# Retention output projection: Strassen operand sums kept as fp32 copies (T1 in SBUF, two quarters through DRAM scratch) and products accumulated in PSUM

A Trainium2 kernel in Tile, reviewed for correctness before it was run.

## The reference

~~~python
import math
import jax
import jax.numpy as jnp
from jax import lax
import numpy as np
D_MODEL = 1024
BATCH = 1
SEQ = 512
DEPTH = 1
DEC_BATCH = 1
DEC_SEQ = 256
PAST_LEN = 128
N_META = 16
NORM_EPS = 1e-6
SSM_WIDTH = D_MODEL // 2
SSM_GROUP = 16
SSM_GROUPS = SSM_WIDTH // SSM_GROUP
SSM_STATE = 64
SSM_DT_MIN = 1e-3
SSM_DT_MAX = 1e-1
RET_HEADS = 4
RET_QK_DIM = 128
RET_V_DIM = 2 * RET_QK_DIM
RET_QK_WIDTH = RET_HEADS * RET_QK_DIM
RET_V_WIDTH = RET_HEADS * RET_V_DIM
RET_CHUNK = 128
ROPE_BASE = 10000.0
D_FF = ((-(-8 * D_MODEL // 3) + 255) // 256) * 256
IN_SPLITS = (SSM_WIDTH, RET_QK_WIDTH, RET_QK_WIDTH, RET_V_WIDTH, RET_V_WIDTH, D_MODEL, D_MODEL)
IN_WIDTH = sum(IN_SPLITS)
IN_SPLIT_POINTS = tuple(sum(IN_SPLITS[:i + 1]) for i in range(len(IN_SPLITS) - 1))
kernel_name = "hybrid_s5_retention_encoder"
def _rmsnorm(x, g):
    xf = x.astype(jnp.float32)
    return xf * lax.rsqrt(jnp.mean(xf * xf, axis=-1, keepdims=True) + NORM_EPS) * g.astype(jnp.float32)
def _rope(x, pos):
    half = x.shape[-1] // 2
    inv = ROPE_BASE ** (-jnp.arange(half, dtype=jnp.float32) / half)
    ang = pos[:, None] * inv[None, :]
    cos = jnp.cos(ang)[None, :, None, :]
    sin = jnp.sin(ang)[None, :, None, :]
    x1, x2 = x[..., :half], x[..., half:]
    return jnp.concatenate([x1 * cos - x2 * sin, x1 * sin + x2 * cos], axis=-1)
def _cplx_scan_combine(e1, e2):
    a1r, a1i, b1r, b1i = e1
    a2r, a2i, b2r, b2i = e2
    return (a1r * a2r - a1i * a2i,
            a1r * a2i + a1i * a2r,
            a2r * b1r - a2i * b1i + b2r,
            a2r * b1i + a2i * b1r + b2i)
def _s5_branch(u, lam_re, lam_im, log_step, b_re, b_im, c_re, c_im, d_skip):
    f32 = jnp.float32
    bsz, seq_len, _ = u.shape
    ug = u.astype(f32).reshape(bsz, seq_len, SSM_GROUPS, SSM_GROUP)
    y = ug * d_skip.astype(f32).reshape(SSM_GROUPS, SSM_GROUP)
    a_shape = (1, seq_len, SSM_GROUPS, SSM_STATE)
    for direction in range(2):
        lr = lam_re[direction].astype(f32)
        li = lam_im[direction].astype(f32)
        dt = jnp.exp(log_step[direction].astype(f32))[:, None]
        mag = jnp.exp(lr * dt)
        ab_re = mag * jnp.cos(li * dt)
        ab_im = mag * jnp.sin(li * dt)
        den = lr * lr + li * li
        nr = ab_re - 1.0
        coef_re = (nr * lr + ab_im * li) / den
        coef_im = (ab_im * lr - nr * li) / den
        br = b_re[direction].astype(f32)
        bi = b_im[direction].astype(f32)
        bb_re = coef_re[..., None] * br - coef_im[..., None] * bi
        bb_im = coef_re[..., None] * bi + coef_im[..., None] * br
        bu_re = jnp.einsum('blgh,gph->blgp', ug, bb_re)
        bu_im = jnp.einsum('blgh,gph->blgp', ug, bb_im)
        a_re = jnp.broadcast_to(ab_re, a_shape)
        a_im = jnp.broadcast_to(ab_im, a_shape)
        _, _, s_re, s_im = lax.associative_scan(
            _cplx_scan_combine, (a_re, a_im, bu_re, bu_im), reverse=(direction == 1), axis=1)
        y = (y + jnp.einsum('blgp,ghp->blgh', s_re, c_re[direction].astype(f32))
             - jnp.einsum('blgp,ghp->blgh', s_im, c_im[direction].astype(f32)))
    return y.reshape(bsz, seq_len, SSM_WIDTH)
def _decay_matrix(log_gf, log_gb, n):
    i = jnp.arange(n)[:, None]
    j = jnp.arange(n)[None, :]
    df = jnp.maximum(i - j, 0).astype(jnp.float32)
    db = jnp.maximum(j - i, 0).astype(jnp.float32)
    return jnp.where(i >= j,
                     jnp.exp(log_gf[:, None, None] * df),
                     jnp.exp(log_gb[:, None, None] * db))
def _retention(q, k, v, log_gf, log_gb):
    bsz, seq_len = q.shape[:2]
    C = RET_CHUNK
    n_chunks = (seq_len - N_META) // C
    qm, km, vm = q[:, :N_META], k[:, :N_META], v[:, :N_META]
    def chunked(t):
        return t[:, N_META:].reshape(bsz, n_chunks, C, RET_HEADS, t.shape[-1])
    qr, kr, vr = chunked(q), chunked(k), chunked(v)
    s_real = jnp.einsum('bnchd,bnshd->bnhcs', qr, kr) * _decay_matrix(log_gf, log_gb, C)
    o_real = jnp.einsum('bnhcs,bnshe->bnche', s_real, vr)
    s_meta = jnp.einsum('bchd,bshd->bhcs', qm, km) * _decay_matrix(log_gf, log_gb, N_META)
    o_meta = jnp.einsum('bhcs,bshe->bche', s_meta, vm)
    pos_c = jnp.arange(C, dtype=jnp.float32)[:, None]
    pos_m = jnp.arange(N_META, dtype=jnp.float32)[:, None]
    xs = (jnp.moveaxis(qr, 1, 0), jnp.moveaxis(kr, 1, 0), jnp.moveaxis(vr, 1, 0))
    wq_f = jnp.exp(log_gf * (pos_c + 1.0))
    wk_f = jnp.exp(log_gf * (C - 1.0 - pos_c))
    carry_f = jnp.exp(log_gf * C)[None, :, None, None]
    state0 = jnp.einsum('bshd,bshe,sh->bhde', km, vm, jnp.exp(log_gf * (N_META - 1.0 - pos_m)))
    def fwd_step(state, chunk):
        qn, kn, vn = chunk
        out = jnp.einsum('bchd,bhde,ch->bche', qn, state, wq_f)
        state = carry_f * state + jnp.einsum('bshd,bshe,sh->bhde', kn, vn, wk_f)
        return state, out
    _, o_fwd = lax.scan(fwd_step, state0, xs)
    wq_b = jnp.exp(log_gb * (C - pos_c))
    wk_b = jnp.exp(log_gb * pos_c)
    carry_b = jnp.exp(log_gb * C)[None, :, None, None]
    def bwd_step(state, chunk):
        qn, kn, vn = chunk
        out = jnp.einsum('bchd,bhde,ch->bche', qn, state, wq_b)
        state = jnp.einsum('bshd,bshe,sh->bhde', kn, vn, wk_b) + carry_b * state
        return state, out
    state_meta, o_bwd = lax.scan(bwd_step, jnp.zeros_like(state0), xs, reverse=True)
    o_meta = o_meta + jnp.einsum('bchd,bhde,ch->bche', qm, state_meta,
                                 jnp.exp(log_gb * (N_META - pos_m)))
    o_real = o_real + jnp.moveaxis(o_fwd + o_bwd, 0, 1)
    return jnp.concatenate(
        [o_meta, o_real.reshape(bsz, n_chunks * C, RET_HEADS, RET_V_DIM)], axis=1)
def _encoder(x, meta_tokens, norm_mix_g, w_in, ssm_lam_re, ssm_lam_im, ssm_log_step,
             ssm_b_re, ssm_b_im, ssm_c_re, ssm_c_im, ssm_d, w_ssm_glu, ret_decay_logit,
             w_ret_out, w_out, norm_ffn_g, w_ffn_in, w_ffn_out, norm_final_g):
    f32 = jnp.float32
    bsz, seq, _ = x.shape
    seq_len = N_META + seq
    h = jnp.concatenate(
        [jnp.broadcast_to(meta_tokens.astype(f32)[None], (bsz, N_META, D_MODEL)), x.astype(f32)], axis=1)
    pos = jnp.arange(seq_len, dtype=f32)
    for layer in range(DEPTH):
        n1 = _rmsnorm(h, norm_mix_g[layer])
        proj = n1 @ w_in[layer].astype(f32)
        u, q, k, v, g_ret, gate_a, gate_b = jnp.split(proj, IN_SPLIT_POINTS, axis=-1)
        y_ssm = jax.nn.gelu(_s5_branch(u, ssm_lam_re[layer], ssm_lam_im[layer], ssm_log_step[layer],
                                       ssm_b_re[layer], ssm_b_im[layer], ssm_c_re[layer],
                                       ssm_c_im[layer], ssm_d[layer]))
        a_val, a_gate = jnp.split(y_ssm @ w_ssm_glu[layer].astype(f32), 2, axis=-1)
        branch_a = a_val * jax.nn.sigmoid(a_gate)
        q = _rope(q.reshape(bsz, seq_len, RET_HEADS, RET_QK_DIM), pos) * (RET_QK_DIM ** -0.5)
        k = _rope(k.reshape(bsz, seq_len, RET_HEADS, RET_QK_DIM), pos)
        v = v.reshape(bsz, seq_len, RET_HEADS, RET_V_DIM)
        log_g = jax.nn.log_sigmoid(ret_decay_logit[layer].astype(f32))
        o = _retention(q, k, v, log_g[0], log_g[1])
        o = o * lax.rsqrt(jnp.mean(o * o, axis=-1, keepdims=True) + NORM_EPS)
        o = o.reshape(bsz, seq_len, RET_V_WIDTH) * jax.nn.silu(g_ret)
        branch_b = o @ w_ret_out[layer].astype(f32)
        mixed = jax.nn.sigmoid(gate_a) * branch_a + jax.nn.sigmoid(gate_b) * branch_b
        h = h + mixed @ w_out[layer].astype(f32)
        n2 = _rmsnorm(h, norm_ffn_g[layer])
        ff_gate, ff_up = jnp.split(n2 @ w_ffn_in[layer].astype(f32), 2, axis=-1)
        h = h + (jax.nn.silu(ff_gate) * ff_up) @ w_ffn_out[layer].astype(f32)
    out = _rmsnorm(h, norm_final_g)
    return out[:, N_META:].astype(x.dtype)
def setup_inputs(seed: int = 0) -> dict:
    key = jax.random.key(seed)
    ks = jax.random.split(key, 24)
    f32 = jnp.float32
    def normal(k, shape):
        return jax.random.normal(k, shape, f32)
    def dense(k, fan_in, fan_out):
        return normal(k, (DEPTH, fan_in, fan_out)) * fan_in ** -0.5
    def gain(k, shape):
        return 1.0 + 0.02 * normal(k, shape)
    ssm_shape = (DEPTH, 2, SSM_GROUPS, SSM_STATE)
    b_shape = (DEPTH, 2, SSM_GROUPS, SSM_STATE, SSM_GROUP)
    c_shape = (DEPTH, 2, SSM_GROUPS, SSM_GROUP, SSM_STATE)
    n_idx = jnp.arange(SSM_STATE, dtype=f32)
    heads = jnp.arange(RET_HEADS, dtype=f32)
    decay_init = jnp.log(2.0 ** (5.0 + heads) - 1.0)
    return {
        "x_prompt": normal(ks[0], (BATCH, SEQ, D_MODEL)),
        "x_sample": normal(ks[1], (DEC_BATCH, DEC_SEQ, D_MODEL)),
        "meta_tokens": 0.5 * normal(ks[2], (N_META, D_MODEL)),
        "norm_mix_g": gain(ks[3], (DEPTH, D_MODEL)),
        "w_in": dense(ks[4], D_MODEL, IN_WIDTH),
        "ssm_lam_re": -0.5 + 0.01 * normal(ks[5], ssm_shape),
        "ssm_lam_im": jnp.pi * n_idx + 0.01 * normal(ks[6], ssm_shape),
        "ssm_log_step": jax.random.uniform(ks[7], (DEPTH, 2, SSM_GROUPS), f32,
                                           math.log(SSM_DT_MIN), math.log(SSM_DT_MAX)),
        "ssm_b_re": normal(ks[8], b_shape) * (2 * SSM_GROUP) ** -0.5,
        "ssm_b_im": normal(ks[9], b_shape) * (2 * SSM_GROUP) ** -0.5,
        "ssm_c_re": 0.5 * normal(ks[10], c_shape),
        "ssm_c_im": 0.5 * normal(ks[11], c_shape),
        "ssm_d": normal(ks[12], (DEPTH, SSM_WIDTH)),
        "w_ssm_glu": dense(ks[13], SSM_WIDTH, 2 * D_MODEL),
        "ret_decay_logit": decay_init + 0.01 * normal(ks[14], (DEPTH, 2, RET_HEADS)),
        "w_ret_out": dense(ks[15], RET_V_WIDTH, D_MODEL),
        "w_out": dense(ks[16], D_MODEL, D_MODEL),
        "norm_ffn_g": gain(ks[17], (DEPTH, D_MODEL)),
        "w_ffn_in": dense(ks[18], D_MODEL, 2 * D_FF),
        "w_ffn_out": dense(ks[19], D_FF, D_MODEL),
        "norm_final_g": gain(ks[20], (D_MODEL,)),
    }
def reference(x_prompt, x_sample, meta_tokens, norm_mix_g, w_in, ssm_lam_re, ssm_lam_im,
              ssm_log_step, ssm_b_re, ssm_b_im, ssm_c_re, ssm_c_im, ssm_d, w_ssm_glu,
              ret_decay_logit, w_ret_out, w_out, norm_ffn_g, w_ffn_in, w_ffn_out, norm_final_g):
    params = (meta_tokens, norm_mix_g, w_in, ssm_lam_re, ssm_lam_im, ssm_log_step,
              ssm_b_re, ssm_b_im, ssm_c_re, ssm_c_im, ssm_d, w_ssm_glu, ret_decay_logit,
              w_ret_out, w_out, norm_ffn_g, w_ffn_in, w_ffn_out, norm_final_g)
    y_prompt = _encoder(x_prompt, *params)
    y_sample = _encoder(x_sample, *params)
    return (y_prompt, y_sample)
_drawn_inputs = setup_inputs
def setup_inputs(seed=0):
    import zlib
    import numpy as np
    out = dict(_drawn_inputs(seed))
    spreads = {}
    factors = {'norm_mix_g': 3.965, 'ssm_lam_re': 8.0, 'norm_ffn_g': 4.087, 'norm_final_g': 2.958}
    for name, (base, spread) in spreads.items():
        noise = np.random.default_rng([zlib.crc32(name.encode()), seed]).standard_normal(out[name].shape)
        drawn = base * np.exp(spread * noise) if base else spread * noise
        out[name] = jnp.asarray(drawn.astype(out[name].dtype))
    for name, factor in factors.items():
        out[name] = (out[name] * factor).astype(out[name].dtype)
    return out
~~~

## The kernel before

This version passed the check below.

Parts that the change does not touch are left out, as marked.

~~~python
import math
from collections import deque
import concourse.bass as bass
import concourse.tile as tile
from concourse import mybir
from concourse.masks import make_identity
F32 = mybir.dt.float32
F32R = mybir.dt.float32r
I32 = mybir.dt.int32
AF = mybir.ActivationFunctionType
ALU = mybir.AluOpType
PSUM = bass.MemoryType.PSUM
DRAM = bass.MemoryType.DRAM
D = 1024
NM = 16
SP = 512
SS = 256
NT = SP + SS
NA = NT + NM
KT = D // 128
H = 4
DV = 256
G = 32
DFF = 2816
KF = DFF // 128
EPS = 1e-6
MAGIC = 12582912.0
QSCALE = 128 ** -0.5
SPILL = 10
WR = 3
WH = 6
EARLY = (1, 2)
AH = 6
WARM = 24
NPLAIN = 20
NC = 3
PV = ((1, 0, 1, 1), (0, 0, 0, 0), (0, 0, 1, 0), (0, 1, 1, 1))
ZR = (0, 1, 0, 1)
PL = {3: (1, 1, 0, 0), 5: (1, 1, 0, 0), 6: (0, 0, 0, 0)}
PLAN = (2, 0, 3, 0, 1, 1)
GE = ((1, 1, 0, 1), (1, 1, 1, 1), (1, 1, 1, 1), (1, 0, 1, 1))
CE = ((1, 0), (1, 1), (1, 0), (1, 1))
RS = ((1, 1, 1, 0), (1, 1, 1, 1), (1, 1, 0, 1), (1, 1, 1, 1))
DE = ((1, 1, 1, 1), (1, 1, 0, 1), (1, 1, 1, 1), (1, 1, 0, 1))
VLP = (0, 1, 2)
SEQ = 'B Z0 A D KS VM F V0 KL QD F C F F V1 F V2 KT S2 F F KU ST QL KR F F O2 S1 VL F Z2 F QU S0 O1 QR F DL Z1 QS F O0 F ZL'
HALF = 3.84
E_T = (0, 0.794)
R_T = (13, 0.997)
D_T = (15, 0.629)
X_T = (45, 1.361)
S_T = (12, 5.4)
T_FREE = 82.607
C_DT = 2.446
Y_T = (73, 3.91)
N0 = 11
def build(nc, tc, I, O):
    V = nc.vector
    A = nc.scalar
    P = nc.gpsimd
    T = nc.tensor
    def pool(name, bufs=1, side=None, space=None):
        kw = {}
        if space is not None:
            kw["space"] = space
        if side is not None:
            kw["side"] = side
        if space is not DRAM:
            kw["reuse_waits"] = "tile"
        return tc.tile_pool(name=name, bufs=bufs, **kw)
    def raw(t):
        return t.bitcast(F32)
    def mm3(out, l, r, start, stop):
# ... lines 74 to 90 left out
    MUL, ADD, SUB = ALU.mult, ALU.add, ALU.subtract
# ... lines 92 to 96 left out
    def leave(cm):
        ctx.remove(cm)
        cm.__exit__(None, None, None)
    dr = enter(pool("dr", space=DRAM))
    uscr = dr.tile([512, 8, 99], F32, name="uscr")
    yscr = dr.tile([512, 8, 97], F32, name="yscr")
    kdscr = dr.tile([G, 16, 15, 16], F32, name="kdscr")
    fbscr = dr.tile([G // 4, 128, 2, 4, 128], F32, name="fbscr")
    kqscr = dr.tile([2 * H, 128, NA], F32, name="kqscr")
    vscr = dr.tile([H, 128, 6, DV], F32, name="vscr")
    vmscr = dr.tile([H, 2 * NM, DV], F32, name="vmscr")
    zscr = dr.tile([H, 128, 6, DV], F32, name="zscr")
    tabscr = dr.tile([H, 128, 6, 256], F32, name="tabscr")
    gascr = dr.tile([KT, 128, NT], F32, name="gascr")
    gbscr = dr.tile([KT, 128, NT], F32, name="gbscr")
# ... lines 112 to 115 left out
    def pair():
        return pp.tile([128, 2, 512], F32, name="pair", tag="pair")
    def single():
        return p1.tile([128, 512], F32, name="single", tag="single")
    cp = enter(pool("cp"))
    ident = cp.tile([128, 128], F32, name="ident")
    make_identity(nc, ident)
    mhalf = cp.tile([128, 8], F32, name="mhalf")
    P.memset(mhalf, -0.5)
    zero8 = cp.tile([128, 8], F32, name="zero8")
# ... lines 126 to 129 left out
    def load(src, p=None):
        if p is None:
            r = wk.tile([128, 1024], F32, name="wraw", tag="wraw", bufs=WR)
        else:
            r = p.tile([128, 1024], F32, name="wrax", tag="wrax")
        nc.sync.dma_start(out=r, in_=src)
        return r
    def convert(x, eng=V, p=wk, bufs=WH, tag="w"):
        hi = p.tile([128, 512], F32R, name="whi", tag=tag + "hi", bufs=bufs)
        lo = p.tile([128, 512], F32R, name="wlo", tag=tag + "lo", bufs=bufs)
        act(hi, x, AF.Copy)
        tt(eng, lo, x, raw(hi), SUB)
        return hi, lo
    def whole(src, **kw):
        box = []
        def first():
            box.append(load(src))
            return convert(box[0][:, 0:512], **kw)
        return [first, lambda: convert(box[0][:, 512:1024], **kw)]
    class Ops:
        def __init__(self, src, ahead):
            self.src, self.q, self.ahead = src, deque(), ahead
        def fill(self, n):
            while len(self.q) < n:
                f = next(self.src, None)
                if f is None:
                    return
# ... lines 157 to 167 left out
    def fetch(*js):
        for j in js:
            if j < len(srcs) and j not in raws:
                raws[j] = load(srcs[j], w4 if j % 4 == 3 else None)
    def plain(j, eng=V):
# ... lines 173 to 188 left out
    def ret_unit(j):
        es = [(V, P)[b] for b in RS[(j - 44) // 2]]
        def pieces():
            g, u = raws[j], raws[j + 1]
            return g[:, 0:512], g[:, 512:1024], u[:, 0:512], u[:, 512:1024]
        def p1():
            fetch(j, j + 1)
            a11, a12, a21, a22 = pieces()
            w = convert(a11)
            tt(es[0], a21, a21, a22, ADD)
            tt(es[1], a11, a21, a11, SUB)
            return w
        def p2():
            a11, a12, a21, a22 = pieces()
            w = convert(a12)
            tt(es[2], a12, a12, a11, SUB)
            return w
        def p6():
            a11, a12, a21, a22 = pieces()
            w = convert(a11)
            tt(es[3], a11, a22, a11, SUB)
            return w
        def p7():
# ... lines 212 to 221 left out
    def pair_unit(i):
# ... lines 223 to 254 left out
        def p4():
            w = convert(pieces()[3])
            if i < 11:
                if i + 1 not in early_sums:
                    units[i + 1] = pair_unit(i + 1)
                early_sums[i + 1]()
# ... lines 261 to 269 left out
    def rstd_of(ss, width, p, n=1, parts=128):
        r = p.tile([128, n], F32, name="rstd", tag="rstd", bufs=4)
        v = p.tile([128, n], F32, name="rvar", tag="rvar", bufs=4)
        y = p.tile([128, n], F32, name="rtmp", tag="rtmp", bufs=4)
# ... lines 274 to 284 left out
    def rstd_from(part, ss, p, n=1):
        r, v, y = (p.tile([128, n], F32, name=m, tag=f"{m}{n}", bufs=3) for m in ("rstd", "rvar", "rtmp"))
        if n == 1:
            ts(P, v, ss, 1.0 / D, MUL, part, ADD)
        else:
            ts(P, v, ss, 1.0 / D, MUL)
            tt(P, v, v, part, ADD)
        tt(P, r, v, mhalf[:, 0:n], ALU.pow)
        if n == 1:
# ... lines 294 to 305 left out
    n1 = [n1p.tile([128, KT, n], F32R, name=f"n1{s}") for s, n in (("hi", NA + NM), ("lo", NA))]
    sp_cm = pool("sp", side="right")
    sp = enter(sp_cm)
    lgc = cp.tile([128, 8], F32, name="lgc")
    dcols = cp.tile([128, 6, 4], F32, name="dcols")
    carry = cp.tile([128, 4], F32, name="carry")
    wm = cp.tile([16, 4], F32, name="wm")
    prm = sp.tile([128, 3, G], F32, name="prm")
    Bb = sp.tile([128, 2, G, 16], F32, name="Bb")
    Cc = sp.tile([128, 2, G, 16], F32, name="Cc")
    pwE = sp.tile([128, 2, 8, G], F32, name="pwE")
    pwF = sp.tile([128, 2, 9, G], F32, name="pwF")
    Dg = sp.tile([48, 16, G], F32, name="Dg")
    dcol = sp.tile([48, G], F32, name="dcol")
    eye = sp.tile([48, 16], F32, name="eye")
    nb = [0]
    tp = []
    def tmp(n=G, dt=F32):
        nb[0] += 1
        return tp[-1].tile([128, n], dt, name=f"pt{nb[0]}", tag="pt", bufs=44 if tp[-1] is x0 else 12)
# ... lines 326 to 359 left out
    pw = sp.tile([128, 2, 9, G], F32, name="pw")
    sc = A8 = None
    def s5_params():
# ... lines 363 to 427 left out
        def powers():
            for st, n in ((1, 1), (2, 2), (4, 4)):
                ts_ = [x0.tile([128, 4, G], F32, name="pq", tag="pq", bufs=4)[:, :n] for _ in range(4)]
                ar = pw[:, 0, st:st + 1, :].to_broadcast([128, n, G])
                ai_ = pw[:, 1, st:st + 1, :].to_broadcast([128, n, G])
                xr, xi = pw[:, 0, 1:1 + n, :], pw[:, 1, 1:1 + n, :]
                for t, a, b in zip(ts_, (xr, xi, xr, xi), (ar, ai_, ai_, ar)):
                    tt(V, t, a, b, MUL)
                    yield
                tt(V, pw[:, 0, st + 1:st + 1 + n, :], ts_[0], ts_[1], SUB)
                yield
                tt(V, pw[:, 1, st + 1:st + 1 + n, :], ts_[2], ts_[3], ADD)
                yield
        bts = [x0.tile([128, G, 16], F32, name="bt", tag="bt", bufs=2) for _ in range(2)]
        def inputs():
            t1, t2, t3, t4, cr, ci, nr = (tmp() for _ in range(7))
            ai = pw[:, 1, 1, :]
            yield from chain(
                lambda: ts(V, nr, pw[:, 0, 1, :], -1.0, ADD),
                lambda: tt(V, t2, ai, li, MUL),
                lambda: tt(V, t3, ai, lr, MUL),
                lambda: tt(V, t1, nr, lr, MUL),
                lambda: tt(V, t4, nr, li, MUL),
                lambda: tt(V, t1, t1, t2, ADD),
                lambda: tt(V, t3, t3, t4, SUB),
                lambda: tt(V, cr, t1, den, MUL),
                lambda: tt(V, ci, t3, den, MUL))
            crb = cr[:, :, None].to_broadcast([128, G, 16])
            cib = ci[:, :, None].to_broadcast([128, G, 16])
# ... lines 457 to 487 left out
    gmix = x0.tile([128, D], F32, name="gmix")
    braw = x0.tile([128, 2, G, 16], F32, name="braw")
    xts = [x0.tile([128, D], F32, name="xt", tag="xt", bufs=7) for _ in range(7)]
    nxs = [x0.tile([128, D], F32, name="nx", tag="nx", bufs=7) for _ in range(7)]
    rows = [128] * 6 + [NM]
    def load_x(i):
        src = I["meta"]
        if i < 6:
            src = I["xp"][128 * i:128 * i + 128] if i < 4 else I["xs"][128 * (i - 4):128 * (i - 4) + 128]
        nc.sync.dma_start(out=xts[i][:rows[i]], in_=src)
    man = tc.manual_schedule()
    man.__enter__()
# ... lines 500 to 518 left out
    def row_scale(i):
        n = rows[i]
        ss = x0.tile([128, 1], F32, name="ss", tag="ss", bufs=4)
# ... lines 522 to 575 left out
    def u_out(m):
        us = s5.tile([128, 8, 99], F32, name="us", tag="us", bufs=2)
# ... lines 578 to 640 left out
    Vt = s5.tile([128, G, 99], F32, name="Vt")
    X = s5.tile([128, 2, G, 99], F32, name="X")
    BK = 4
    NB = G // BK
    def gbank(b, pwt, t0, Bm, neg):
        gs = slice(b * BK, (b + 1) * BK)
        er9 = s5t.tile([128, BK, 9, 16], F32, name="er", tag="er", bufs=2)
        ei9 = s5t.tile([128, BK, 9, 16], F32, name="ei", tag="ei", bufs=2)
# ... lines 649 to 657 left out
        tm = s5.tile([128, BK, 8, 16], F32, name="tm", tag="tm", bufs=1)
        tn = s5t.tile([128, BK, 8, 16], F32, name="tn", tag="tn", bufs=1)
# ... lines 660 to 667 left out
    def e_lane():
        def transposed(e):
            et = s5.tile([128, 2, BK, 128], F32, name="et", tag="et", bufs=2)
# ... lines 671 to 706 left out
    def scan_lane():
        Xf = X.rearrange("p r g c -> p (r g) c")
        A8f = sc[:, 0:128].rearrange("p (k x) -> p k x", k=2)
        def step(dst, src, nseq, parts):
            pv = sc[:parts, 128:128 + 128 * nseq].rearrange("p (s k x) -> p s k x", s=nseq, k=2)
            sh = [parts, nseq, 2, 64]
# ... lines 713 to 730 left out
    def table_lane():
        bms = [s5t.tile([128, 2, BK, 48], F32, name=f"bm{i}") for i in range(2)]
# ... lines 733 to 735 left out
        for b in range(NB + 2):
# ... lines 737 to 754 left out
            if 0 < b < NB + 1:
# ... lines 756 to 758 left out
                ks = s5t.tile([48, BK, 9, 16], F32, name="ks", tag="ks", bufs=2)
# ... lines 760 to 770 left out
    GK = 2 * math.sqrt(2 / math.pi)
    def y_lane():
# ... lines 773 to 775 left out
        def load_t(b2):
            tables(2 * b2 + 1)
            tg = s5.tile([128, 2 * BK, 128], F32, name="tg", tag="tg", bufs=2)
# ... lines 779 to 782 left out
        def load_f(b):
            tables(b)
            fb = s5.tile([128, 2, BK, 128], F32, name="fb", tag="et", bufs=2)
            nc.sync.dma_start(out=fb, in_=fbscr[b])
            return fb
        def carried(b):
            gs = slice(b * BK, (b + 1) * BK)
            sy = s5.tile([128, 2, BK, 97], F32, name="sy", tag="us", bufs=2)
# ... lines 791 to 803 left out
        for b in range(NB + 1):
# ... lines 805 to 819 left out
            if b > 0:
                c = b - 1
                psv = pss.pop(c)
                if c % 2 == 0:
                    yss[c // 2] = s5.tile([128, 2 * BK, 97], F32, name="ys", tag="ys", bufs=2)
                ys = yss[c // 2]
                t1 = s5.tile([128, BK, 97], F32, name="gt1", tag="tm", bufs=1)
# ... lines 827 to 869 left out
    def ret_tables():
        def rt(tag):
            return s5.tile([128, 2, 256], F32, name="rt", tag=tag, bufs=2)
# ... lines 873 to 895 left out
    KH = [slice(0, 4), slice(4, 8)]
    TH = [slice(0, 384), slice(384, 768)]
    def quarter(r, c):
        return [x[:, KH[r], TH[c]] for x in n1]
    B11, B21, T1, T2, B22, T3, T4 = range(7)
    nops = {B11: quarter(0, 0), B21: quarter(1, 0), B22: quarter(1, 1), T1: quarter(0, 1)}
    def rsum(out, op, c, eng):
        hi, lo = (raw(x[:, c]) for x in nops[op])
        tt(eng, out, hi, lo, ADD)
    def n1_split(op, c, x, eng=V):
        hi, lo = nops[op]
        act(hi[:, c], x, AF.Copy)
        tt(eng, lo[:, c], x, raw(hi[:, c]), SUB)
    def sums_lane():
        for c in range(4):
            x, y = (tc_.tile([128, 384], F32, name=n, tag=n) for n in ("sx", "sy"))
            rsum(y, T1, c, P)
            rsum(x, B22, c, P)
            tt(P, x, x, y, SUB)
            rsum(y, B11, c, P)
            yield
            n1_split(T3, c, x)
            tt(P, y, y, x, ADD)
            hi, lo = (raw(t[:, c]) for t in nops[B21])
            tt(P, x, hi, y, SUB)
            tt(P, x, x, lo, ADD)
            yield
            n1_split(T2, c, y)
            n1_split(T4, c, x)
            yield
    dlg = s5.tile([128, 8], F32, name="dlg")
    midx = s5.tile([16, 1], F32, name="midx")
    rel = s5.tile([128, 2, 256], F32, name="rel")
    jrow = s5.tile([128, 256], F32, name="jrow")
# ... lines 930 to 937 left out
    def passed(t):
        clock[0] += t
        while events and events[0][0] <= clock[0] + 0.01:
            run_event(events.popleft()[1])
    cms = {}
    def run_event(name):
        nonlocal tn1, tc_
        if name == "free":
            for n in "es":
                for _ in lanes[n]:
                    pass
# ... lines 949 to 952 left out
            for op in (T4, T3, T2):
                nops[op] = [tn1.tile([128, 4, 384], F32R, name=f"n1t{op}{x}") for x in ("hi", "lo")]
# ... lines 955 to 961 left out
    def bank():
        banked[0] += 1
        return pb.tile([128, 512], F32, name="bank", tag="bank")
    def small(name, bufs=1):
        return gp.tile([128, 384], F32, name=name, tag=name, bufs=bufs)
    def mm3_onto(out, l, r):
        for a, b in ((0, 0), (0, 1), (1, 0)):
            T.matmul(out, l[a], r[b], start=False, stop=False, skip_group_check=True)
    def product(op, ops, kt=4, onto=None):
        w = ws.next()
        ps = bank()[:, :384] if onto is None else onto
        for k in range(kt):
            l, r = [x[:, k * 128:(k + 1) * 128] for x in w], [x[:, k, :] for x in ops[op]]
            if onto is None:
                mm3(ps, l, r, k == 0, k == kt - 1)
            else:
                mm3_onto(ps, l, r)
        return ps
    def gate_pair(i, done):
        def prod(op):
            return product(op, nops)
        q1, u1, u2 = small("q1"), small("u1"), small("u2")
        act(q1, prod(B11), AF.Copy)
        yield
        c11 = small("c", NC)
        tt(V, c11, prod(B21), q1, ADD)
        done(i, 0, 0, c11)
        yield
        tt(V, u1, prod(T2), q1, ADD)
        yield
        c12 = small("c", NC)
        tt(V, c12, prod(B22), u1, ADD)
        yield
        tt(V, u2, prod(T3), u1, ADD)
        yield
        c21 = small("c", NC)
        tt(V, c21, prod(T4), u2, ADD)
        done(i, 1, 0, c21)
        yield
        c22 = small("c", NC)
        p5 = prod(T1)
        tt(V, c12, p5, c12, ADD)
        done(i, 0, 1, c12)
        tt(V, c22, p5, u2, ADD)
        done(i, 1, 1, c22)
        yield
# ... lines 1008 to 1014 left out
    def hilo(name, shape, src, eng=V, p=None):
        p = p or hp
        hi = p.tile(shape, F32R, name=name + "hi", tag=name + "hi")
        lo = p.tile(shape, F32R, name=name + "lo", tag=name + "lo")
        act(hi, src, AF.Copy)
        tt(eng, lo, src, raw(hi), SUB)
        return hi, lo
    def tab(h, name, j, bufs=1, p=None):
        t = (p or hp).tile([128, 2, 256], F32, name=name, tag=name, bufs=bufs)
        nc.sync.dma_start(out=t, in_=tabscr[h][:, 2 * j:2 * j + 2])
        return t
    def rotated(i, n):
        x = (hp if i % 2 else ha).tile([128, NA], F32, name="kr", tag="qr" if i % 2 else "kr", bufs=1 + i % 2)
        s = ha.tile([128, NA], F32, name="sw", tag="sw", bufs=1)
# ... lines 1029 to 1075 left out
    VP = (2, 0, 1)
    def vr():
        return ha.tile([128, 2, DV], F32, name="vr", tag="vr", bufs=2)
# ... lines 1079 to 1091 left out
    def v_split(h, i):
        if i == 0:
            st[h]["v"] = [hp.tile([128, 6, DV], F32R, name=n, tag=n) for n in ("vhi", "vlo")]
        j = 2 * VP[i]
        vhi, vlo = (x[:, j:j + 2] for x in st[h]["v"])
        act(vhi, st[h]["vr", i], AF.Copy)
        tt(P if i in VLP else V, vlo, st[h]["vr", i], raw(vhi), SUB)
        if i == 0:
            v_load(h, 2)
    def k_states(h):
# ... lines 1102 to 1108 left out
        kmw = ha.tile([16, 128], F32, name="kmw", tag="kmw")
# ... lines 1110 to 1112 left out
    def states(h):
        vhi, vlo = st[h]["v"]
        kw = st[h]["kw"]
        S0 = hp.tile([128, DV], F32, name="S0", tag="S0")
        S1 = hp.tile([128, DV], F32, name="S1", tag="S1")
        Sb = hp.tile([128, DV], F32, name="Sb", tag="Sb")
# ... lines 1119 to 1129 left out
    def scores(h, ch):
# ... lines 1131 to 1136 left out
        sr = hp.tile([128, 512], F32, name="sr", tag="sr", bufs=1)
        tt(V, sr, ps, dm.rearrange("p a b -> p (a b)"), MUL)
        st[h]["s", ch] = hilo("sT", [128, 512], sr)
    def outs(h, ch):
# ... lines 1141 to 1154 left out
        ss = hp.tile([128, 2], F32, name="ssr", tag="ssr", bufs=3)
        zo = hp.tile([128, 2, DV], F32, name="zo", tag="zo", bufs=1)
# ... lines 1157 to 1169 left out
    def t1_sum(c, eng):
        x = small(("q1", "u1", "u2")[c]) if c < 3 else hp.tile([128, 512], F32, name="sr", tag="sr", bufs=1)[:, :384]
        b1 = hp.tile([128, 2, DV], F32, name="zo", tag="zo", bufs=1).rearrange("p a b -> p (a b)")[:, :384]
        rsum(x, T1, c, eng)
        rsum(b1, B11, c, eng)
        tt(eng, x, x, b1, SUB)
        t1s[c] = x
    def b_start():
# ... lines 1178 to 1190 left out
        tabs.extend(ha.tile([128, SP + NM], F32, name=n) for n in ("cosT", "sinT"))
# ... lines 1192 to 1218 left out
    def stage():
        return s5.tile([128, NA], F32, name="sgst", tag="sgst", bufs=2)
# ... lines 1221 to 1255 left out
    def v_last(h):
        w = []
        pre = b_steps()
        for g in ((0, 1), (2, 3), (4, 5, 6)):
            ps = [bank() for _ in g]
            for kh in range(2):
                if len(w) < 4:
                    w += ws.two()
                for p, j in zip(ps, g):
                    v_block(p[:128 if j < 6 else 2 * NM, :DV], j, w, kh)
                    next(pre, None)
                if len(g) > 2 and kh == 0:
                    ws.fill(4)
            for p, j in zip(ps, g):
                n = 128 if j < 6 else 2 * NM
                s = small("c", NC)[:n, :DV]
                act(s, p[:n, :DV], AF.Copy)
                nc.sync.dma_start(out=vscr[h][:, j] if j < 6 else vmscr[h], in_=s)
# ... lines 1274 to 1307 left out
    def z_load(h):
        if h < H:
            z = g2.tile([128, 6, DV], F32, name="z", tag="z", bufs=2)
# ... lines 1311 to 1321 left out
    def t1_split(h, c):
        if h == 0:
            n1_split(T1, c, t1s[c])
    for h in range(H):
        calls = {
# ... lines 1327 to 1345 left out
    def operand(p, op):
        return [p.tile([128, 4, 384], F32R, name=f"z{op}{x}") for x in ("hi", "lo")]
    zops = {op: operand(ztp, op) for op in (B11, B21, B22, T1)}
    def z_features(h, r, c, sg):
        yield
        yield
        ps = bank()[:, :384]
        for i in range(3):
            T.transpose(ps[:, i * 128:i * 128 + 128], zs[h][:, 3 * c + i, r * 128:(r + 1) * 128], ident)
        x = sg
        tt(V, x, ps, x, MUL)
        yield
        k = 2 * (h % 2) + r
        if h < 2 and c:
            for t in zops[B11]:
                tt(V, x, x, raw(t[:, k]), SUB)
            yield
        z_split((T1 if c else B11) if h < 2 else (B22 if c else B21), k, x)
        yield
        if h >= 2 and c:
            hi, lo = zops[T1]
            e = P if ZR[k] else V
            tt(e, zr[k], x, raw(hi[:, k]), SUB)
            tt(e, zr[k], zr[k], raw(lo[:, k]), SUB)
    def z_split(op, k, x, eng=V):
        hi, lo = (t[:, k] for t in zops[op])
        act(hi, x, AF.Copy)
        tt(eng, lo, x, raw(hi), SUB)
    todo = []
    def g_done(h, r, c, x):
        s = g2.tile([128, 384], F32, name="gs", tag="gs", bufs=4)
# ... lines 1377 to 1379 left out
    def forward():
        for t in list(todo):
            if next(t, todo) is todo:
                todo.remove(t)
    zr_cm = pool("zr")
    zrp = enter(zr_cm)
    zr = [zrp.tile([128, 384], F32, name=f"zr{i}") for i in range(4)]
    for h in range(H):
        if h:
            z_load(h + 1)
        for _ in gate_pair(h, g_done):
            forward()
    first = {}
    for op in (B11, T1):
        for m in range(2):
            first[m, op] = product(op, zops)
            forward()
    while todo:
# ... lines 1398 to 1405 left out
    glp = enter(gl_cm)
    zops.update({op: operand(zt2, op) for op in (T2, T3, T4)})
    yT = [glp.tile([128, 4, NT], F32R, name=f"yT{x}") for x in ("hi", "lo")]
    def slot(name="sgb"):
        return glp.tile([128, 2, 384], F32, name=name, tag="sgb", bufs=8)
    def small(name):
        return glp.tile([128, 384], F32, name=name, tag=name, bufs=2)
    zy = [t[:, c] for t in (slot("zy"), slot("zy")) for c in range(2)]
    def z_less(dst, src, op, part, sign, es):
        for c in range(4):
            t = raw(zops[op][part][:, c])
            if sign < 0:
                tt(es[c], dst[c], t, src[c], SUB)
            else:
                tt(es[c], dst[c], src[c], t, ADD if sign else SUB)
    def z_splits(op, src):
        for c in range(4):
            z_split(op, c, src[c], P if PL[op][c] else V)
    sgbs = []
    def sgb_load(m):
        t = slot()
        nc.sync.dma_start(out=t, in_=gbscr[m].rearrange("p (b c) -> p b c", b=2))
        sgbs.append(t)
    def gated(m, c, x):
        tt((V, P)[GE[m // 2][2 * (m % 2) + c]], sgbs[m][:, c], x, sgbs[m][:, c], MUL)
    def ret_pair(i, ps=None):
        q1, q5, u, c12 = (small(n) for n in ("q1", "q5", "u", "c12"))
        if ps:
            act(q1, ps[0], AF.Copy)
            act(q5, ps[1], AF.Copy)
            yield
        else:
            act(q1, product(B11, zops), AF.Copy)
            yield
        c = small("c")
        tt(V, c, product(B21, zops), q1, ADD)
        gated(2 * i, 0, c)
        yield
        if not ps:
            act(q5, product(T1, zops), AF.Copy)
            yield
        tt(V, c12, product(B22, zops), q5, ADD)
        yield
        tt(V, u, product(T2, zops), q1, ADD)
        tt((V, P)[CE[i][0]], c12, c12, u, ADD)
        gated(2 * i, 1, c12)
        yield
        tt(V, u, product(T3, zops), u, ADD)
        tt((V, P)[CE[i][1]], q5, q5, u, ADD)
        gated(2 * i + 1, 1, q5)
        yield
        tt(V, u, product(T4, zops), u, ADD)
        gated(2 * i + 1, 0, u)
        yield
    def y_load(m):
        yr = glp.tile([128, 8, 97], F32, name="yr", tag="yr", bufs=2)
        nc.sync.dma_start(out=yr, in_=yscr[128 * m:128 * m + 128])
        return yr
    def y_split(m, yr):
        for lo_, hi_, c0 in ((0, SP, 0), (SP, NT, 65)):
# ... lines 1466 to 1468 left out
            act(oh, yr[:, :, c0:c0 + n], AF.Copy)
            tt(V, ol, yr[:, :, c0:c0 + n], raw(oh), SUB)
    for m in range(4):
        sgb_load(m)
    rp = [ret_pair(m, (first[m, B11], first[m, T1])) for m in range(2)]
    stages = [lambda: z_splits(T2, zr),
              lambda: z_less(zy, zr, B11, 0, 0, [(V, P)[b] for b in PV[0]]),
              lambda: z_less(zy, zy, B11, 1, 0, [(V, P)[b] for b in PV[1]]),
              lambda: z_splits(T3, zy),
              lambda: z_less(zr, zr, B21, 0, -1, [(V, P)[b] for b in PV[2]]),
              lambda: z_less(zr, zr, B21, 1, 1, [(V, P)[b] for b in PV[3]]),
              lambda: z_splits(T4, zr)]
    plan = [lambda n=n: [stages.pop(0)() for _ in range(n)] for n in PLAN]
    for r in rp:
        next(r)
    for i in range(10):
        if i < len(plan):
            plan[i]()
# ... lines 1487 to 1490 left out
    for i in range(2, 4):
        for j, _ in enumerate(ret_pair(i)):
            if j in (2, 4):
                m = 2 * i - 4 + (j > 2)
# ... lines 1495 to 1507 left out
    mx2 = [mxps[0].tile([128, KT, 384], F32R, name=f"mx2{s}") for s in ("hi", "lo")]
    mx1 = [mxps[1].tile([128, KT, 384], F32R, name=f"mx1{s}") for s in ("hi", "lo")]
# ... lines 1510 to 1514 left out
    for m in range(KT):
        sga = glp.tile([128, 2, 384], F32, name="sga", tag="yr", bufs=2)
        nc.sync.dma_start(out=sga, in_=gascr[m].rearrange("p (b c) -> p b c", b=2))
        w = ws.two()
        psg = glu_block(w, 512)
        sg = [small(n) for n in ("q1", "q5")]
        for b in range(2):
            act(sg[b], psg[b], AF.Sigmoid)
            tt(P, sg[b], sg[b], sga[:, b], MUL)
        psv = glu_block(w, 0)
        for b, mxh in enumerate((mx1, mx2)):
            tt(V, sg[b], psv[b], sg[b], MUL)
            tt(P, sg[b], sg[b], sgbs[m][:, b], ADD)
            act(mxh[0][:, m], sg[b], AF.Copy)
            tt(V, mxh[1][:, m], sg[b], raw(mxh[0][:, m]), SUB)
    leave(gl_cm)
    leave(w4_cm)
    hp2 = enter(pool("hp2", side="right"))
    hres = hp2.tile([128, 6, D], F32, name="hres")
    gffn = hp2.tile([128, D], F32, name="gffn")
# ... lines 1535 to 1539 left out
    n2pa = enter(n2pa_cm)
    B11, B21, T1, T2, B22, T3, T4 = range(7)
    n2 = [[n2pa.tile([128, 4, 384], F32R, name=f"n2{op}{s}") for s in ("hi", "lo")] for op in range(2)]
    boxes = {}
    def fetch2(m):
        if m < KF and m not in boxes:
            boxes[m] = load(I["wfi"][2 * m]), load(I["wfi"][2 * m + 1], fp if m % 2 else None)
    def ffn_early(m):
# ... lines 1548 to 1637 left out
    def rows_first(ps, j, mid):
        b1 = wx.tile([128, 4, 128], F32, name="b1", tag="b1", bufs=3)
        for op in (B11, B21):
            hi, lo = at(op, j)
            act(hi, ps[op], AF.Copy)
            tt(V, lo, ps[op], raw(hi), SUB)
        act(b1, ps[0], AF.Copy)
        keep[j] = b1
        mid()
    def rows_second(ps, j, nx, mid):
        b1 = keep[j]
        h21, l21 = (raw(x) for x in at(B21, j))
        hi = {op: at(op, j)[0] for op in (T1, T2, B22, T3, T4)}
        lo = {op: at(op, j)[1] for op in (T1, T2, B22, T3, T4)}
        x1, x2 = (nx[:, c:c + 512].rearrange("p (q c) -> p q c", q=4) for c in (0, 512))
        x3, x4 = (wx.tile([128, 4, 128], F32, name="xc", tag="xc", bufs=2) for _ in range(2))
        def low(e, op, x):
            tt(e, lo[op], x, raw(hi[op]), SUB)
        tt(V, x1, ps[0], b1, SUB)
        act(hi[T1], x1, AF.Copy)
        tt(V, x2, ps[1], x1, SUB)
        act(b1, ps[0], AF.Copy)
        tt(P, x4, h21, x2, SUB)
        act(hi[T2], x2, AF.Copy)
        tt(P, x4, x4, l21, ADD)
        low(V, T1, x1)
        tt(V, x3, ps[1], b1, SUB)
        act(hi[B22], ps[1], AF.Copy)
        mid()
        tt(V, lo[B22], ps[1], raw(hi[B22]), SUB)
        low(V, T2, x2)
        act(hi[T3], x3, AF.Copy)
        act(hi[T4], x4, AF.Copy)
        low(P, T3, x3)
        low(V, T4, x4)
    keep = {}
    def none():
# ... lines 1675 to 1680 left out
    def row_stats(i):
        nx = wx.tile([128, D], F32, name="nx2", tag="nx2", bufs=2)
        ss = wx.tile([128, 1], F32, name="ss", tag="ss", bufs=4)
# ... lines 1684 to 1693 left out
    for i in range(6):
        if i == 3:
# ... lines 1696 to 1698 left out
            n2 += [[n2pb.tile([128, 4, 384], F32R, name=f"n2{op}{s}") for s in ("hi", "lo")]
# ... lines 1700 to 1716 left out
    ws.fill(6)
    pre = {(m, op): product(op, n2) for m in EARLY for op in (B11, B21)}
    ws.fill(4)
    pt = rows_transposed(nxs[5][0])
    rows_second(pt, 2, nxs[5][0], lambda: ws.fill(4))
    for op in (B11, B21):
        pre[0, op] = product(op, n2)
    leave(mx_cms[0])
    leave(we_cm)
# ... lines 1726 to 1729 left out
    def small(name, bufs=1):
        return f1.tile([128, 384], F32, name=name, tag=name, bufs=bufs)
    early = {}
    for m in (0,) + EARLY:
        q1, c11 = small("q1", 3), small("c11", 3)
        act(q1, pre[m, B11], AF.Copy)
        tt(V, c11, pre[m, B21], q1, ADD)
        early[m] = pre[m, B11], c11
    ws.ahead = 4
    ws.fill(4)
# ... lines 1740 to 1749 left out
    ffscr = dr.tile([SPILL, 128, NT], F32, name="ffscr")
    def prod(op, onto=None):
        return product(op, n2, onto=onto)
    def gate(c11):
        sA = small("sA")
        act(sA, c11, AF.Sigmoid)
        tt(V, sA, c11, sA, MUL)
        return sA
    def pair_sum(ps, q1):
        c11 = small("c11", 3)
        tt(V, c11, ps, q1, ADD)
        return c11
    def gated(m, fr):
        q5, u2, c12, sB = (small(n) for n in ("q5", "u2", "c12", "sB"))
        if m in early:
            u, c11 = early[m]
            y = prod(T1)
            act(q5, y, AF.Copy)
            yield
            sA = gate(c11)
        else:
            u = prod(B11)
            q1 = small("q1", 3)
            act(q1, u, AF.Copy)
            yield
            sA = gate(pair_sum(prod(B21), q1))
            y = prod(T1)
            act(q5, y, AF.Copy)
        prod(T2, u)
        act(u2, u, AF.Copy)
        prod(B22, y)
        tt(V, c12, y, u2, ADD)
        act(sB, c12, AF.Sigmoid)
        tt(V, sB, c12, sB, MUL)
        prod(T3, u)
        tt(V, q5, u, q5, ADD)
        tt(V, fr[:, 384:], q5, sB, MUL)
        yield
        prod(T4, u)
        tt(V, fr[:, 0:384], u, sA, MUL)
        if m == 3:
# ... lines 1791 to 1799 left out
    def gated_last(get, fr):
        q1 = small("q1", 3)
        q5, u2, c12, sB = (small(n) for n in ("q5", "u2", "c12", "sB"))
        act(q1, get(B11), AF.Copy)
        sA = gate(pair_sum(get(B21), q1))
        yield
        act(q5, get(T1), AF.Copy)
        tt(V, u2, get(T2), q1, ADD)
        tt(P, c12, u2, q5, ADD)
        yield
        tt(V, c12, get(B22), c12, ADD)
        act(sB, c12, AF.Sigmoid)
        tt(P, sB, c12, sB, MUL)
        yield
        tt(V, u2, get(T3), u2, ADD)
        tt(P, q5, u2, q5, ADD)
        tt(P, fr[:, 384:], q5, sB, MUL)
        yield
        tt(V, u2, get(T4), u2, ADD)
        tt(V, fr[:, 0:384], u2, sA, MUL)
    before = None
    for m in range(KF):
        fr = fp.tile([128, NT], F32, name="fr", tag="fr", bufs=KF - SPILL)
        ffs.append(fr)
        if m == KF - 1:
            break
        g = gated(m, fr)
        next(g)
        if before:
            next(before)
        next(g)
        before = g
    done = [prod(B11)]
    next(before)
    done += [prod(op) for op in range(1, 7)]
# ... lines 1835 to 1838 left out
    for n in ("ahi", "alo"):
        f2r.tile([128, 384], F32R, name=n, tag=n, bufs=AH)
    def fback():
        return f2r.tile([128, NT], F32, name="fback", tag="fback", bufs=SPILL)
    def w21():
        return f2r.tile([128, 1024], F32, name="w21", tag="w21", bufs=6)
# ... lines 1845 to 1850 left out
    def halves_of(a, w, stage):
        ahi = f2r.tile([128, 384], F32R, name="ahi", tag="ahi", bufs=AH)
        whi = wk.tile([128, 512], F32R, name="whi", tag="whi", bufs=WH)
# ... lines 1854 to 1860 left out
        def rest():
            alo = f2r.tile([128, 384], F32R, name="alo", tag="alo", bufs=AH)
            wlo = wk.tile([128, 512], F32R, name="wlo", tag="wlo", bufs=WH)
            tt(V, alo, a, raw(ahi), SUB)
            tt(V, wlo, x, raw(whi), SUB)
            return (ahi, alo), (whi, wlo)
        return rest
    class Pair:
# ... lines 1869 to 1872 left out
        def load(self, hf):
            src = I["wfo"][hf, self.p]
            if hf:
                t = w21()
            elif self.j < WR:
                return load(src)
            else:
                t = f2r.tile([128, 1024], F32, name="w20", tag="w20", bufs=3)
            nc.sync.dma_start(out=t, in_=src)
            return t
        def rows(self):
# ... lines 1884 to 1889 left out
        def operands(self, op):
            if not self.f:
                self.rows()
            (fa, fb), wa = self.f, self.w[0]
            a11, a21, a12, a22 = fa[:, 0:384], fa[:, 384:], fb[:, 0:384], fb[:, 384:]
            b11, b21 = wa[:, 0:512], wa[:, 512:]
            if len(self.w) > 1:
                b12, b22 = self.w[1][:, 0:512], self.w[1][:, 512:]
            stage = op not in (P2, P1) and (op != P4 or self.p in groups[0])
            if op == P2:
                a, b = a12, b21
# ... lines 1901 to 1923 left out
    def f2src():
        it = f2items()
        begun = [next(it)()]
        def one():
            f = next(it, None)
            begun.append(f and f())
            return begun.pop(0)()
        for _ in range(7 * len(order)):
            yield one
    def f2items():
        for n, g in enumerate(groups):
            prs = [Pair(p, j, False) for j, p in enumerate(g)]
            for op in range(7):
# ... lines 1937 to 1952 left out
    def slot8(i):
        return pc.tile([128, 512], F32, name=f"acc{i % 8}", tag=f"acc{i % 8}")
# ... lines 1955 to 1960 left out
    fss = f2.tile([128, 12], F32, name="fss")
# ... lines 1962 to 1964 left out
    def row_tile():
        return f2.tile([128, 512], F32, name="yq", tag="yq", bufs=7)
# ... lines 1967 to 1976 left out
    def square(h, s):
        yo = f2.tile([128, 512], F32, name="yo", tag="yo", bufs=1)
# ... lines 1979 to 2133 left out
def kernel(**inputs):
# ... lines 2135 to 2138 left out
    ins = {k: nc.dram_tensor(f"in_{k}", a.shape, F32, kind="ExternalInput").ap() for k, a in arrays.items()}
    outs = {
        "yp": nc.dram_tensor("out_yp", (SP, D), F32, kind="ExternalOutput").ap(),
        "ys": nc.dram_tensor("out_ys", (SS, D), F32, kind="ExternalOutput").ap(),
# ... lines 2143 to 2148 left out
~~~

## The change

The retention output projection is a seven-product Strassen-Winograd multiplication. The change lets the T2, T3, T4 and B22 products accumulate in the PSUM banks that already hold B11 and T1, which removes several Vector and GpSimd adds. T1 is now built in `zr` in fp32, so T2 is one subtraction. The first-column quarters are saved to `zxscr` and read back into the `sgb` slots, so that T3 and T4 also take one subtraction each instead of two against hi/lo halves.

~~~diff
--- before.py
+++ after.py
@@ -33,14 +33,13 @@
 AH = 6
 WARM = 24
 NPLAIN = 20
 NC = 3
-PV = ((1, 0, 1, 1), (0, 0, 0, 0), (0, 0, 1, 0), (0, 1, 1, 1))
+PV = ((1, 0, 1, 0), (0, 1, 0, 1))
 ZR = (0, 1, 0, 1)
 PL = {3: (1, 1, 0, 0), 5: (1, 1, 0, 0), 6: (0, 0, 0, 0)}
-PLAN = (2, 0, 3, 0, 1, 1)
+PLAN = (2, 1, 1, 1)
 GE = ((1, 1, 0, 1), (1, 1, 1, 1), (1, 1, 1, 1), (1, 0, 1, 1))
-CE = ((1, 0), (1, 1), (1, 0), (1, 1))
 RS = ((1, 1, 1, 0), (1, 1, 1, 1), (1, 1, 0, 1), (1, 1, 1, 1))
 DE = ((1, 1, 1, 1), (1, 1, 0, 1), (1, 1, 1, 1), (1, 1, 0, 1))
 VLP = (0, 1, 2)
 SEQ = 'B Z0 A D KS VM F V0 KL QD F C F F V1 F V2 KT S2 F F KU ST QL KR F F O2 S1 VL F Z2 F QU S0 O1 QR F DL Z1 QS F O0 F ZL'
@@ -1351,23 +1350,23 @@
         yield
         ps = bank()[:, :384]
         for i in range(3):
             T.transpose(ps[:, i * 128:i * 128 + 128], zs[h][:, 3 * c + i, r * 128:(r + 1) * 128], ident)
-        x = sg
-        tt(V, x, ps, x, MUL)
-        yield
         k = 2 * (h % 2) + r
-        if h < 2 and c:
+        op = (T1 if c else B11) if h < 2 else (B22 if c else B21)
+        x = zr[k] if op == T1 else sg
+        tt(V, x, ps, sg, MUL)
+        yield
+        if op == T1:
             for t in zops[B11]:
                 tt(V, x, x, raw(t[:, k]), SUB)
             yield
-        z_split((T1 if c else B11) if h < 2 else (B22 if c else B21), k, x)
-        yield
-        if h >= 2 and c:
-            hi, lo = zops[T1]
-            e = P if ZR[k] else V
-            tt(e, zr[k], x, raw(hi[:, k]), SUB)
-            tt(e, zr[k], zr[k], raw(lo[:, k]), SUB)
+        z_split(op, k, x)
+        if not c:
+            nc.sync.dma_start(out=zxscr[op][k], in_=x)
+        yield
+        if op == B22:
+            tt(P if ZR[k] else V, zr[k], x, zr[k], SUB)
     def z_split(op, k, x, eng=V):
         hi, lo = (t[:, k] for t in zops[op])
         act(hi, x, AF.Copy)
         tt(eng, lo, x, raw(hi), SUB)
@@ -1383,8 +1382,9 @@
                 todo.remove(t)
     zr_cm = pool("zr")
     zrp = enter(zr_cm)
     zr = [zrp.tile([128, 384], F32, name=f"zr{i}") for i in range(4)]
+    zxscr = {op: dr.tile([4, 128, 384], F32, name=f"zxscr{op}") for op in (B11, B21)}
     for h in range(H):
         if h:
             z_load(h + 1)
         for _ in gate_pair(h, g_done):
@@ -1409,16 +1409,17 @@
     def slot(name="sgb"):
         return glp.tile([128, 2, 384], F32, name=name, tag="sgb", bufs=8)
     def small(name):
         return glp.tile([128, 384], F32, name=name, tag=name, bufs=2)
-    zy = [t[:, c] for t in (slot("zy"), slot("zy")) for c in range(2)]
-    def z_less(dst, src, op, part, sign, es):
+    def z_load_back(op):
+        ts_ = [slot("zb") for _ in range(2)]
+        for i, t in enumerate(ts_):
+            nc.sync.dma_start(out=t, in_=zxscr[op][2 * i:2 * i + 2].rearrange("k p c -> p k c"))
+        return [t[:, c] for t in ts_ for c in range(2)]
+    t3, t4 = z_load_back(B11), z_load_back(B21)
+    def z_less(dst, a, b, es):
         for c in range(4):
-            t = raw(zops[op][part][:, c])
-            if sign < 0:
-                tt(es[c], dst[c], t, src[c], SUB)
-            else:
-                tt(es[c], dst[c], src[c], t, ADD if sign else SUB)
+            tt((V, P)[es[c]], dst[c], a[c], b[c], SUB)
     def z_splits(op, src):
         for c in range(4):
             z_split(op, c, src[c], P if PL[op][c] else V)
     sgbs = []
@@ -1428,35 +1429,39 @@
         sgbs.append(t)
     def gated(m, c, x):
         tt((V, P)[GE[m // 2][2 * (m % 2) + c]], sgbs[m][:, c], x, sgbs[m][:, c], MUL)
     def ret_pair(i, ps=None):
-        q1, q5, u, c12 = (small(n) for n in ("q1", "q5", "u", "c12"))
+        q1, q5, u2, c12 = (small(n) for n in ("q1", "q5", "u", "c12"))
         if ps:
-            act(q1, ps[0], AF.Copy)
-            act(q5, ps[1], AF.Copy)
+            u, y = ps
+            act(q1, u, AF.Copy)
+            act(q5, y, AF.Copy)
             yield
         else:
-            act(q1, product(B11, zops), AF.Copy)
+            u = product(B11, zops)
+            act(q1, u, AF.Copy)
             yield
         c = small("c")
         tt(V, c, product(B21, zops), q1, ADD)
         gated(2 * i, 0, c)
         yield
         if not ps:
-            act(q5, product(T1, zops), AF.Copy)
-            yield
-        tt(V, c12, product(B22, zops), q5, ADD)
-        yield
-        tt(V, u, product(T2, zops), q1, ADD)
-        tt((V, P)[CE[i][0]], c12, c12, u, ADD)
+            y = product(T1, zops)
+            act(q5, y, AF.Copy)
+            yield
+        product(B22, zops, onto=y)
+        yield
+        product(T2, zops, onto=u)
+        act(u2, u, AF.Copy)
+        tt(V, c12, y, u2, ADD)
         gated(2 * i, 1, c12)
         yield
-        tt(V, u, product(T3, zops), u, ADD)
-        tt((V, P)[CE[i][1]], q5, q5, u, ADD)
+        product(T3, zops, onto=u)
+        tt(V, q5, u, q5, ADD)
         gated(2 * i + 1, 1, q5)
         yield
-        tt(V, u, product(T4, zops), u, ADD)
-        gated(2 * i + 1, 0, u)
+        product(T4, zops, onto=u)
+        tt(V, sgbs[2 * i + 1][:, 0], u, sgbs[2 * i + 1][:, 0], MUL)
         yield
     def y_load(m):
         yr = glp.tile([128, 8, 97], F32, name="yr", tag="yr", bufs=2)
         nc.sync.dma_start(out=yr, in_=yscr[128 * m:128 * m + 128])
@@ -1471,14 +1476,12 @@
     for m in range(4):
         sgb_load(m)
     rp = [ret_pair(m, (first[m, B11], first[m, T1])) for m in range(2)]
     stages = [lambda: z_splits(T2, zr),
-              lambda: z_less(zy, zr, B11, 0, 0, [(V, P)[b] for b in PV[0]]),
-              lambda: z_less(zy, zy, B11, 1, 0, [(V, P)[b] for b in PV[1]]),
-              lambda: z_splits(T3, zy),
-              lambda: z_less(zr, zr, B21, 0, -1, [(V, P)[b] for b in PV[2]]),
-              lambda: z_less(zr, zr, B21, 1, 1, [(V, P)[b] for b in PV[3]]),
-              lambda: z_splits(T4, zr)]
+              lambda: z_less(t3, zr, t3, PV[0]),
+              lambda: z_splits(T3, t3),
+              lambda: z_less(t4, t4, zr, PV[1]),
+              lambda: z_splits(T4, t4)]
     plan = [lambda n=n: [stages.pop(0)() for _ in range(n)] for n in PLAN]
     for r in rp:
         next(r)
     for i in range(10):
~~~

## The check

The check is the build for the chip, then a run in the instruction-level simulator with its race detector on. The run must end, and the outputs must be finite and agree with the reference within bounds. The ways it can end:

A. it passes
B. a data race: two accesses to the same memory (SBUF, PSUM or DRAM) that nothing orders, a PSUM bank conflict among them
C. a semaphore race: a wait that different increments can meet, or an increment or clear that is not ordered with a wait and can change what the wait sees
D. deadlock or hang: instructions wait on each other for ever, whether the build finds the cycle, the simulator stops, or the run times out
E. NaN or inf turns up in an output or on the way
F. wrong values: finite, but they differ from the reference by more than the check allows
G. a read of memory that was never written or still holds another tile's data, or an access out of bounds
H. the build refuses the kernel: no space, an operand or instruction that the hardware rules do not allow, or a check of the builder such as low-precision accumulation
I. the chip stops the program with an error

## The review, before the run

**Algebra of the operands.** For `h < 2, c = 1`, `zr[k]` becomes Z12 − Z11, which is T1. For B22, `tt(P if ZR[k] else V, zr[k], x, zr[k], SUB)` gives Z22 − T1, which is T2. The index `k = 2 * (h % 2) + r` pairs head h with head h+2 as before.
- `z_less(t3, zr, t3, PV[0])` is T2 − Z11, the old T3.
- `z_less(t4, t4, zr, PV[1])` is Z21 − T2, the old T4.
- `zr` is no longer overwritten between these stages.

**Algebra of the outputs.**
- After `product(T2, zops, onto=u)`, u is B11+T2. `u2` copies it, and c12 = (T1+B22) + u2.
- T3 then lands on u, and `tt(V, q5, u, q5, ADD)` adds the saved plain T1. T4 finishes u.
- All four quarters equal the old sums.
- `q5` is copied from y before B22 accumulates, and `q1` is copied before T2, so program order supplies the right values.

**PSUM accumulation.** `product` starts u and y with `k == 0`, so the written bits of their 384 columns are set. `mm3_onto` uses `start=False`, and no other group shares those banks. The FFN's `gated` already uses this path. Tile orders the ACT and Vector reads against the next PE write. The last multiply reads u on V, not P, so GpSimd never touches PSUM.

**Bank count.** u0, u1, y0 and y1 are now held, plus up to two B21 banks, so six live at once after the transposes. The FFN's early products hold a similar number. A strict rotation could block here, because u0 outlives eight later `bank()` calls. The old `sgb` tag shows that slots come from a free pool. It had two `zy` tiles and eight gate tiles over eight slots, with the gate tiles live until the GLU loop.

**Product order.** B21, (T1), B22, T2, T3, T4 is unchanged, so `ws.next()` still hands out matching weights. The yields per `ret_pair` are also unchanged: six with `ps`, seven without. The ten `range(10)` trips and the `j in (2, 4)` tests still fit.

**DRAM scratch.** `not c` covers B11 (h = 0, 1) and B21 (h = 2, 3), r = 0, 1, so all four k of both tensors are written. `while todo` drains before `z_load_back`. `zxscr` comes from the tracked `dr` pool, so store then load is ordered. The store reads `sg`, which nothing changes afterwards, and its `gs` slot waits for the DMA. The view `"k p c -> p k c"` matches [128, 2, 384].

**Stages.** PLAN (2,1,1,1) sums to five stages. T2 is split before trip 0, T3 before trip 1 and T4 before trip 3. With the two pairs alternating, T2 is first consumed on trip 4, T3 on 6 and T4 on 8.

**sgb slots, the place to trust least.** Four `zb` tiles plus `sgb_load(0..3)` fill all eight slots at once; before, two were spare. Gate tiles 4 and 5 need t3's slots, free after plan[1]. Tiles 6 and 7 need t4's slots, free after plan[3]. These loads sit in lines not shown. They must precede `ret_pair(2)` and `ret_pair(3)`. A load of tile 4 on trip 0, or of tile 6 before plan[3], would wait for its slot, a deadlock if that slot's last read needs work queued behind the load. The early stage placement fits later loads.

**Space, lifetimes and numerics.**
- SBUF tags and sizes are the same, and `zr` is last read earlier than before.
- `q1`, `q5`, `u`, `c12` and `c` have two buffers for two interleaved pairs.
- T1 and T2 in plain fp32 are at least as exact as the hi/lo sums.
- `CE` is removed along with its only visible uses.

Chances: A 83, B 2, C 1, D 7, E 1, F 2, G 1, H 3, I 0.

Forecast: A

## The result

The version passed the check. It also gave the right result on a Trainium2 chip.

## An earlier try

An earlier version of this change deadlocked:

~~~text
DeadlockException: Deadlock detected!
Tile gs_5828 (needed by I-5829, InstActivation from kernel.py::88) is waiting for a slot of tag 'gs' (without tag= or offset=, a tile's tag is its name) of pool 'g2' (bufs=4); all of that tag's slots are held by gs_5659, gs_5748, gs_5771, gs_5775.
Tile wrax_5848 (needed by I-5849, InstDMACopy from kernel.py::134) is waiting for a slot of tag 'wrax' (without tag= or offset=, a tile's tag is its name) of pool 'w4' (bufs=1); all of that tag's slots are held by wrax_5406.
If the tiles on a line above must be live at the same time, raise bufs= for their tag or give some of them another tag.
  line 2149, in kernel: with tile.TileContext(nc) as tc:
~~~

From that version to this one:

~~~diff
--- before.py
+++ after.py
@@ -1351,25 +1351,24 @@
         ps = bank()[:, :384]
         for i in range(3):
             T.transpose(ps[:, i * 128:i * 128 + 128], zs[h][:, 3 * c + i, r * 128:(r + 1) * 128], ident)
         k = 2 * (h % 2) + r
         op = (T1 if c else B11) if h < 2 else (B22 if c else B21)
         x = zr[k] if op == T1 else sg
         tt(V, x, ps, sg, MUL)
         yield
         if op == T1:
-            tt(V, x, x, zx.pop(k), SUB)
+            for t in zops[B11]:
+                tt(V, x, x, raw(t[:, k]), SUB)
             yield
         z_split(op, k, x)
         if not c:
             nc.sync.dma_start(out=zxscr[op][k], in_=x)
-            if op == B11:
-                zx[k] = x
         yield
         if op == B22:
             tt(P if ZR[k] else V, zr[k], x, zr[k], SUB)
     def z_split(op, k, x, eng=V):
         hi, lo = (t[:, k] for t in zops[op])
         act(hi, x, AF.Copy)
         tt(eng, lo, x, raw(hi), SUB)
     todo = []
     def g_done(h, r, c, x):
@@ -1378,19 +1377,18 @@
         tt((V, P)[DE[h][2 * r + c]], s, x, s, MUL)
         todo.append(z_features(h, r, c, s))
     def forward():
         for t in list(todo):
             if next(t, todo) is todo:
                 todo.remove(t)
     zr_cm = pool("zr")
     zrp = enter(zr_cm)
     zr = [zrp.tile([128, 384], F32, name=f"zr{i}") for i in range(4)]
-    zx = {}
     zxscr = {op: dr.tile([4, 128, 384], F32, name=f"zxscr{op}") for op in (B11, B21)}
     for h in range(H):
         if h:
             z_load(h + 1)
         for _ in gate_pair(h, g_done):
             forward()
     first = {}
     for op in (B11, T1):
         for m in range(2):
~~~

## Which parts matter

Each of these was run through the same check:

- the change without its part at lines 37 to 42 (from `PV = ((1, 0, 1, 1), (0, 0, 0, 0), (0, 0, 1, 0), (0, 1, 1, 1))`) of the kernel before: was refused by the build ("IndexError: pop from empty list /   line 2149, in kernel: build(nc, tc, ins, outs) /   line 1490, in build: plan[i]()")

## Why

**The `gs` slots decide it.** The tag has four buffers: `s = g2.tile([128, 384], F32, name="gs", tag="gs", bufs=4)`. Each `gate_pair` calls `done` four times, in the order c11, c21, c12, c22. A forward pass over `todo` follows each of its seven yields.

A `z_features` generator transposes and multiplies on its third forward pass. It splits on the fourth, except that T1 subtracts on the fourth and splits on the fifth.

In code order, c11's generator is appended before the second yield, so it splits and stores at the fifth. The next head's c11 writes its new `gs` before that head's second yield. By then c21 has only multiplied, and c12 and c22 have not been transposed. Three tiles are live and one is new, which makes four, with none to spare.

The earlier try kept B11's tile with `zx[k] = x` until `tt(V, x, x, zx.pop(k), SUB)`. For r = 0 that subtraction is c12's fourth pass, at the next head's third yield. The waiting first write stands before the second yield, so the holder's last read comes after the waiter in code. Five tiles are then needed.

By this count the fifth `gs` is head 1's c11, and the four holders are head 0's. The tool named four holders and a higher-numbered waiter, which agrees. Going back to `for t in zops[B11]:` frees the slot early, and that version passes. The `zxscr` store was in both versions, so on its own it was not the cause.

The report also shows `wrax` waiting. Neither diff touches that tag, and the wait went away with `zx`. A conversion queued behind the blocked activation would explain it, but no run isolates it.

**Stage counts.** `PLAN = (2, 1, 1, 1)` sums to the five entries of `stages`. The run with the old constants shows the slip. Its first three entries use up all five stages, and the 1 at index 4 pops from an empty list, which gives the printed IndexError.

**`sgb` slots.** Four `zb` tiles and `sgb_load(0..3)` fill all eight. t3 is last read by `z_splits(T3, t3)` in `plan[1]`, and t4 by `z_splits(T4, t4)` in `plan[3]`. The loads of tiles 4 to 7 are in lines left out. The pass shows they stand late enough, but not by how much.

**PSUM accumulation.** `product(B11, zops)` starts its bank with `k == 0`. `product(T2, zops, onto=u)` then adds with `start=False`. As the Trainium skill's PSUM page states, such a matmul adds where the written bit is set. The copies `act(q5, y, AF.Copy)` and `act(u2, u, AF.Copy)` stand before the next product into the same bank, and Tile orders each read before that write. Copying after that product would give a wrong sum (not run).

In the lines shown, eight more `bank()` calls follow u0 before it is released: three first products, three transposes and two B21 products. The pool's size is left out, and the pass shows it suffices.

**Engine of the last multiply.** `tt(V, sgbs[2 * i + 1][:, 0], u, ...)` replaces `gated(2 * i + 1, 0, u)`. `GE[i][2]` is 1 for i = 1, 2 and 3, so `gated` would have put a PSUM operand on GpSimd, which cannot access PSUM (not run).

**DRAM round trip.** `if not c:` stores all four k of both tensors. The loads stand after the `while todo` loop, and `zxscr` is a tile of a Tile pool, so the load waits for the store. Without that wait, issuing both DMAs from `nc.sync` would not order them (not run).

**Algebra.** `zr[k]` is T1, then T2 after the B22 step. T3 is T2 − B11 and T4 is B21 − T2, as before. Both the simulator's comparison and the chip's result agree.

Nothing shown measures whether the change is faster.

## On a chip

The race detector reported no unordered access to the PSUM banks or to `zxscr`, but a simulator pass alone is not a run under the chip's own timing. The Trainium skill's DMA page says a later DMA may read stale data unless it waits for the earlier one's completion. Here a Trainium2 run gave the right result, which is evidence for this build and not a proof over every timing.

## The review in hindsight

The forecast was right, and the main steps hold. The operand algebra is sound, the five stages match `PLAN`, the copies precede each accumulation, and the last multiply stays on Vector. The count of eight later `bank()` calls after u0 also holds for the lines shown.

There is one real flaw. The review named the `sgb` slots as the place of least trust and gave `gs` only a clause: "its `gs` slot waits for the DMA". It never counted that tag. The numbers were printed: `bufs=4` in `g_done`, four `done` calls per `gate_pair`, and a forward pass after every yield. Walking those passes gives four live `gs` tiles at the next head's c11, with no spare. The earlier try deadlocked there by holding one tile a few yields longer.

The `sgb` argument rested on loads that are left out, so it could only be made conditional. The review said so.

## What to carry to other kernels

When a change keeps a tile alive for a later generator step, list the allocations of its tag in code order. Count the tiles whose last read comes after the next first write, because one reference kept too long deadlocked the earlier try with `bufs=4`. When a staged list shrinks, check that the plan that pops from it sums to the new length. When an operand moves from SBUF to PSUM, check the engine choice of every instruction that reads it, since GpSimd cannot access PSUM.
